# A change to a kernel

A Trainium2 kernel in raw Bass. Each change is traced through the code before it is run; then its result is given, and at the end why.

## The inputs

From the reference program:

~~~python
D_MODEL = 1024
BATCH = 1
SEQ = 2048
DEPTH = 1
DEC_BATCH = 1
DEC_SEQ = 512
PAST_LEN = 128
MIX_WIDTH = D_MODEL
RET_WIDTH = MIX_WIDTH // 2
RET_HEADS = 4
RET_DK = RET_WIDTH // RET_HEADS
RET_DV = RET_WIDTH // RET_HEADS
RET_CHUNK = 128
MLA_HEADS = 8
MLA_D_NOPE = 64
MLA_D_ROPE = 32
MLA_D_V = (MIX_WIDTH - RET_WIDTH) // MLA_HEADS
MLA_Q_LORA = D_MODEL // 4
MLA_KV_LORA = D_MODEL // 8
MLA_BLOCK_Q = 128
N_EXPERTS = 16
EXPERT_FF = D_MODEL
EC_CAPACITY_FACTOR = 2
ROPE_BASE = 10000.0
LN_EPS = 1e-5
RMS_EPS = 1e-6
DN_ALPHA = (2.0 * DEPTH) ** 0.25
DN_BETA = (8.0 * DEPTH) ** -0.25
IN_COLS = 4 * RET_WIDTH + MLA_Q_LORA + MLA_KV_LORA + MLA_D_ROPE
kernel_name = "hymba_retnet_mla_ec_moe_encoder"
_drawn_inputs = setup_inputs
def setup_inputs(seed: int = 0) -> dict:
    key = jax.random.key(seed)
    ks = jax.random.split(key, 24)
    f32 = jnp.float32
    nrm = lambda k, shape, scale: jax.random.normal(k, shape, f32) * scale
    decay_base = jnp.asarray(np.log(2.0 ** (5 + np.arange(RET_HEADS)) - 1.0), f32)
    return {
        "x_prompt": nrm(ks[0], (BATCH, SEQ, D_MODEL), 1.0),
        "x_sample": nrm(ks[1], (DEC_BATCH, DEC_SEQ, D_MODEL), 1.0),
        "w_in": nrm(ks[2], (DEPTH, D_MODEL, IN_COLS), D_MODEL ** -0.5),
        "ret_decay_fwd": decay_base[None] + nrm(ks[3], (DEPTH, RET_HEADS), 0.1),
        "ret_decay_bwd": decay_base[None] + nrm(ks[4], (DEPTH, RET_HEADS), 0.1),
        "ret_gn_w": 1.0 + nrm(ks[5], (DEPTH, RET_WIDTH), 0.01),
        "mla_q_norm_w": 1.0 + nrm(ks[6], (DEPTH, MLA_Q_LORA), 0.01),
        "mla_w_uq": nrm(ks[7], (DEPTH, MLA_Q_LORA, MLA_HEADS * (MLA_D_NOPE + MLA_D_ROPE)), MLA_Q_LORA ** -0.5),
        "mla_kv_norm_w": 1.0 + nrm(ks[8], (DEPTH, MLA_KV_LORA), 0.01),
        "mla_w_ukv": nrm(ks[9], (DEPTH, MLA_KV_LORA, MLA_HEADS * (MLA_D_NOPE + MLA_D_V)), MLA_KV_LORA ** -0.5),
        "mla_out_norm_w": 1.0 + nrm(ks[10], (DEPTH, MLA_HEADS * MLA_D_V), 0.01),
        "w_out": nrm(ks[11], (DEPTH, MIX_WIDTH, D_MODEL), MIX_WIDTH ** -0.5 * DN_BETA),
        "ln1_w": 1.0 + nrm(ks[12], (DEPTH, D_MODEL), 0.01),
        "ln1_b": nrm(ks[13], (DEPTH, D_MODEL), 0.01),
        "w_router": nrm(ks[14], (DEPTH, D_MODEL, N_EXPERTS), D_MODEL ** -0.5),
        "w_gate": nrm(ks[15], (DEPTH, N_EXPERTS, D_MODEL, EXPERT_FF), D_MODEL ** -0.5),
        "w_up": nrm(ks[16], (DEPTH, N_EXPERTS, D_MODEL, EXPERT_FF), D_MODEL ** -0.5),
        "w_down": nrm(ks[17], (DEPTH, N_EXPERTS, EXPERT_FF, D_MODEL), EXPERT_FF ** -0.5 * DN_BETA),
        "ln2_w": 1.0 + nrm(ks[18], (DEPTH, D_MODEL), 0.01),
        "ln2_b": nrm(ks[19], (DEPTH, D_MODEL), 0.01),
    }
def setup_inputs(seed=0):
    import zlib
    import numpy as np
    out = dict(_drawn_inputs(seed))
    spreads = {}
    factors = {'ret_gn_w': 8.0,
     'mla_q_norm_w': 8.0,
     'mla_kv_norm_w': 7.296,
     'mla_out_norm_w': 8.0,
     'ln1_w': 4.835,
     'ln1_b': 5.082,
     'ln2_w': 5.783,
     'ln2_b': 5.681}
    for name, (base, spread) in spreads.items():
        noise = np.random.default_rng([zlib.crc32(name.encode()), seed]).standard_normal(out[name].shape)
        drawn = base * np.exp(spread * noise) if base else spread * noise
        out[name] = __import__('jax').numpy.asarray(drawn.astype(out[name].dtype))
    for name, factor in factors.items():
        out[name] = (out[name] * factor).astype(out[name].dtype)
    return out
~~~

## The kernel

This version passes the check below. Parts that the changes do not touch are left out, as marked.

~~~python
from contextlib import ExitStack
import concourse.bass as bass
from concourse import mybir
F32 = mybir.dt.float32
F32R = mybir.dt.float32r
BF16 = mybir.dt.bfloat16
F16 = mybir.dt.float16
I32 = mybir.dt.int32
ALU = mybir.AluOpType
ACT = mybir.ActivationFunctionType
AX = mybir.AxisListType.X
P = 128
D = 1024
DK = D // P
SEQ_P, SEQ_S = 2048, 512
T = SEQ_P + SEQ_S
NT = T // P
NTP = SEQ_P // P
RH, RD = 4, 128
RW = RH * RD
QL, KVL, KR = 256, 128, 32
LAT = QL + KVL + KR
MH, MN, MV = 8, 64, 64
E, FF = 16, 1024
CAP_P, CAP_S = 2 * SEQ_P // E, 2 * SEQ_S // E
# ... lines 26 to 29 left out
C_ID, C_TRI, C_D1, C_D2 = 0, 128, 256, 384
# ... lines 31 to 34 left out
C_W = C_TOK + 2 * NT
# ... lines 36 to 45 left out
def bc(ap, axis, shape):
    return ap.unsqueeze(axis).to_broadcast(shape)
# ... lines 48 to 71 left out
def setup_phase(c, ctx):
# ... lines 73 to 75 left out
    c.const = ctx.enter_context(nc.sbuf_tensor("const", [P, C_W], F32))
# ... lines 77 to 86 left out
def split_weights(c, ph, name, src, hi, lo, width, n_stage=2):
# ... lines 88 to 90 left out
    rows = src.rearrange("(k p) n -> k p n", p=P)
    def load(sp, first, past):
        for k in range(first, past):
            wait_from_one(sp, lo_made, k - n_stage + 1)
            sp.dma_start(stage[k % n_stage], rows[k]).then_inc(loaded[k % n_stage], 16)
# ... lines 96 to 108 left out
def retention_forward_phase(c):
# ... lines 110 to 112 left out
    with ExitStack() as ph:
        sb = lambda n, s, dt=F32: ph.enter_context(nc.sbuf_tensor(n, s, dt))
# ... lines 115 to 145 left out
        ps = c.psum
        rows = d["x"].rearrange("(t p) n -> t p n", p=P)
# ... lines 148 to 165 left out
        with nc.Block(no_gpsimd_drain=True) as block:
            @block.sync
            def _(sp):
                def load_x(b):
                    sp.dma_start(x[b][:], rows[b]).then_inc(x_in[b], 16)
                def load_rope(b):
                    sp.dma_start(rt[b][:].rearrange("p a n -> p (a n)"), rope_rows[b]).then_inc(rt_in[b], 16)
                sp.dma_start(c.const[:, C_ID:C_ID + P], d["consts"][:, C_ID:C_ID + P]).then_inc(ident_in, 16)
                load_x(0)
                load_w(sp, 0, 5)
                sp.dma_start(c.const[:, C_ID + P:C_W], d["consts"][:, C_ID + P:C_W]).then_inc(const_in, 16)
# ... lines 177 to 181 left out
                def slot(t, b):
# ... lines 183 to 187 left out
                    if not isinstance(t, int) or 0 < t < NT - 1:
                        sp.wait_ge(s["x_turned"], t)
                        sp.wait_ge(s["k_rotated"], t)
                        sp.dma_start(x[1 - b][:], rows[t + 1]).then_inc(x_in[1 - b], 16)
# ... lines 192 to 342 left out
            def _(v):
                steps = [0]
                def step(ins):
                    steps[0] += 1
                    ins.then_inc(ln_steps, 1)
                    v.wait_ge(ln_steps, steps[0])
# ... lines 349 to 363 left out
                def rotate(t, b, bank, out, projected, turning, rotated, last_rotated, last):
                    v.wait_ge(projected, t + 1)
                    v.wait_ge(rt_in[b], t * 8 + (16 if b == 0 else 8))
                    wait_from_one(v, last_rotated, last)
# ... lines 368 to 377 left out
                def slot(t, b):
                    before, now, after = edge(t)
                    o = 1 - b
                    if now:
                        first = isinstance(t, int) and t == 0
                        rotate(t, b, FIRST_BANKS[0] if first else B_Q, q[b], s["q_projected"], s["q_turning"], s["q_rotated"], s["k_rotated"], t)
                        rotate(t, b, FIRST_BANKS[1] if first else B_K, k_[b], s["k_projected"], s["k_turning"], s["k_rotated"], s["q_rotated"], t + 1)
                    if before:
# ... lines 386 to 389 left out
                        v.scalar_tensor_tensor(out=decayed[:], in0=state[o][:], scalar=keep,
                                               in1=bc(c.cd[:, 0, :], 2, [P, RH, RD]), op0=ALU.mult, op1=ALU.mult
# ... lines 392 to 399 left out
                    if now:
# ... lines 401 to 403 left out
                        for f in range(2):
                            ins = v.tensor_tensor(vw[b][:, :, f, :], v_[b][:], bc(c.kw[:, :, f], 2, [P, RH, RD]),
                                                  ALU.mult)
                        ins.then_inc(s["v_weighted"], 1)
                    if before:
                        v.wait_ge(s["crossed"], t)
                        v.tensor_tensor(weighted[:], ps[:, 5, :].rearrange("p (h e) -> p h e", h=RH),
                                        bc(c.qw[:, 0, :], 2, [P, RH, RD]), ALU.mult).then_inc(s["cross_weighted"], 1)
# ... lines 412 to 425 left out
            def _(g):
# ... lines 427 to 430 left out
                def step(ins):
                    steps[0] += 1
                    ins.then_inc(log_steps, 1)
                    g.wait_ge(log_steps, steps[0])
# ... lines 435 to 444 left out
                def make_exponents():
                    pos = lambda j: c.const[:, C_POS + j:C_POS + j + 1]
                    g.wait_ge(const_in, 16)
                    for out, at, direction in ((arg, C_D1, 0), (probs, C_D2, 1)):
                        step(g.tensor_tensor(out[:], bc(c.const[:, at:at + P], 1, [P, RH, P]),
                                             bc(c.lg[:, direction, :], 2, [P, RH, P]), ALU.mult))
# ... lines 451 to 456 left out
def retention_backward_phase(c, latents):
# ... lines 458 to 470 left out
    with ExitStack() as ph:
        sb = lambda n, s, dt=F32: ph.enter_context(nc.sbuf_tensor(n, s, dt))
# ... lines 473 to 531 left out
        ps = c.psum
# ... lines 533 to 536 left out
        at_block = lambda u: slice((3 - u % 4) * P, (4 - u % 4) * P)
# ... lines 538 to 546 left out
        def uq_parts(k, dst):
# ... lines 548 to 550 left out
            for g in range(2):
                hh = h + g
                parts.append((src[:, g, :, 0:MN], dst[:, :, hh * MN:(hh + 1) * MN]))
                for a in range(2):
                    at = 512 + 256 * a + KR * hh
                    parts.append((src[:, g, :, MN + KR * a:MN + KR * (a + 1)], dst[:, :, at:at + KR]))
# ... lines 557 to 563 left out
        def wait_stored(eng, u, what):
            last = pair_no[u, what]
            for b in range(HOMES):
                stores = sum(1 for n in range(last + 1) if home[n] == b)
# ... lines 568 to 582 left out
        with nc.Block(no_gpsimd_drain=True) as block:
            @block.sync
            def _(sp):
# ... lines 586 to 605 left out
                def load_cos_sin(i):
# ... lines 607 to 609 left out
                    cols = slice((NB - 1 - i) * 512, (NB - i) * 512)
# ... lines 611 to 614 left out
                def store_pair(u, what):
                    i, step = preps(u)
                    tb = NB - 1 - i
                    cols = slice(tb * 512, (tb + 1) * 512)
# ... lines 619 to 674 left out
            def _(g):
# ... lines 676 to 680 left out
                KQ, first = MN + KR, slice(0, 512)
# ... lines 682 to 684 left out
                g.dma_start(q_hi[0:MN, first].bitcast(F32), d["qn"][0, 0:MN, first]).then_inc(c.head0_in, 16)
                wait_stored(g, NT + 2, "R")
                g.dma_start(q_hi[MN:KQ, first].bitcast(F32), d["qr"][0, 0:KR, first]).then_inc(c.head0_in, 16)
            @block.tensor
            def _(pe):
# ... lines 690 to 703 left out
                def prepare(u, what):
# ... lines 705 to 714 left out
                    if what == "V":
# ... lines 716 to 718 left out
                        cols = slice(step * P, (step + 1) * P)
                        ins = mm3(pe, out, (ckv_ring[b][0][:, cols], ckv_ring[b][1][:, cols]), wv, True, True)
                    elif what == "K":
                        cols = slice(step * P, (step + 1) * P)
                        ins = mm3(pe, out, (wk[0][:, cols], wk[1][:, cols]), ckv_ring[b], True, True)
                    else:
                        at = step * P if what == "Q" else 512 + (step % 2) * 256 + (step // 2) * P
                        cols = slice(at, at + P)
# ... lines 727 to 729 left out
                def project_first():
                    pe.wait_ge(x_in[0], 32)
                    for k in range(DK):
                        pe.wait_ge(s["w_lo_made"], k + 1)
                        x_k, first, last = (x_hi[0][:, k, :], x_lo[0][:, k, :]), k == 0, k == DK - 1
                        gate_ins = mm3(pe, ps[:, 2, :], x_k, (w_hi[:, k, 0:RW], w_lo[:, k, 0:RW]), first, last)
                        lat_ins = mm3(pe, ps[:, 3, 0:LAT], x_k, (w_hi[:, k, RW:W], w_lo[:, k, RW:W]), first, last)
# ... lines 737 to 855 left out
            def _(v):
# ... lines 857 to 884 left out
                for u in range(LAST):
                    now, before, prep = u < NT, 1 <= u <= NT, u >= PREP0
                    b = u % 2
                    if now:
# ... lines 889 to 892 left out
                        v.tensor_tensor(weighted[:], ps[:, 4, :].rearrange("p (h e) -> p h e", h=RH),
                                        bc(c.qw[:, 1, :], 2, [P, RH, RD]), ALU.mult).then_inc(s["cross_weighted"], 1)
                        keep = c.const[:, C_KEEP + NT + tile(u):C_KEEP + NT + tile(u) + 1]
                        wait_from_one(v, s["state_made"], u)
                        v.scalar_tensor_tensor(out=decayed[:], in0=state[b][:], scalar=keep,
                                               in1=bc(c.cd[:, 1, :], 2, [P, RH, RD]), op0=ALU.mult, op1=ALU.mult
# ... lines 899 to 931 left out
                    if now:
# ... lines 933 to 950 left out
                        for j in range(2):
                            at = QL + KVL + (1 - j) * half
                            ins = v.tensor_tensor(kr_rot2[:, j * half:(j + 1) * half], ps[:, 3, at:at + half],
# ... lines 954 to 996 left out
def key_tile(j):
    return 2 * (j % 8) if j < 32 else NTP + 2 * (j - 32)
# ... lines 999 to 1025 left out
def attention_phase(c, latents):
    nc, d = c.nc, c.d
    ps = c.psum
    c.clear_semaphores()
    KQ = MN + KR
# ... lines 1031 to 1036 left out
    with ExitStack() as ph:
        sb = lambda n, s, dt=F32: ph.enter_context(nc.sbuf_tensor(n, s, dt))
# ... lines 1039 to 1043 left out
        wide = lambda at: at.rearrange("p (z n) -> p z n", z=2)
        added = [wide(latents[4][:, D * b:D * (b + 1)]) for b in range(2)]
        added_up = [latents[4][:, 2 * D:T], sb("added_up1", [P, 512])[:]]
        ones = sb("ones_col", [P, 64])
# ... lines 1048 to 1095 left out
        with nc.Block(no_gpsimd_drain=True) as block:
            @block.sync
            def _(sp):
                def load(h, i):
                    b, w = h % 2, i // 3 if i < 6 else i - 6
                    rows, rot, heads = slice(MN * h, MN * (h + 1)), slice(KR * h, KR * (h + 1)), slice(MV * h, MV * (h + 1))
                    arrived = (hi_in, lo_in)[w][b]
                    if i in (0, 3):
                        sp.dma_start(kT[b][w][0:MN, :].bitcast(F32), d["kn"][w, rows, :]).then_inc(arrived, 16)
                    elif i in (1, 4):
                        sp.dma_start(qT[b][w][0:MN, :].bitcast(F32), d["qn"][w, rows, :]).then_inc(arrived, 16)
# ... lines 1107 to 1130 left out
                load_queries(slice(512, T), rest_in)
# ... lines 1132 to 1165 left out
            def _(pe):
                def unit(n):
# ... lines 1168 to 1177 left out
                    for z in range(2):
                        if qb < 4:
                            qt, kb = 4 * qb + r // 2, 2 * (r % 2) + z
                        else:
                            qt, kb = NTP + 2 * r + z, 4
# ... lines 1183 to 1185 left out
                def score(g, half):
# ... lines 1187 to 1199 left out
                    q_cols = slice(512 * qb, 512 * (qb + 1))
                    rows = slice((key_tile(j) + half) * P, (key_tile(j) + half + 1) * P)
                    ins = mm3(pe, ps[:, 2 * (g % 2) + half, :], (kT[b][0][0:KQ + 1, rows], kT[b][1][0:KQ + 1, rows]),
# ... lines 1203 to 1205 left out
                def mix(g):
                    h, j = g // SLOTS, g % SLOTS
                    b = h % 2
                    first, last = j % 8 == 0, j in (7, 15, 23, 31, 33)
# ... lines 1210 to 1212 left out
                    if first:
                        wait_from_one(pe, s["o_taken"], block_no(g))
                    pe.wait_ge(s["lo_made"], g + 1)
                    for z in range(2):
                        pe.matmul(ps[0:MV + 1, 7, :], vals[b][:, key_tile(j) + z, MV:2 * MV + 1], p_lo[g % 4][:, z, :],
                                  start=first and z == 0, stop=last and z == 1)
                    for z in range(2):
                        ins = pe.matmul(ps[:, 4, :], vals[b][:, key_tile(j) + z, 0:2 * MV], p_hi[g % 4][:, z, :],
                                        start=first and z == 0, stop=last and z == 1)
                    ins.then_inc(s["mixed"], 1)
                def turn_out(n, units):
# ... lines 1224 to 1228 left out
                    for q in range(4):
                        pe.transpose(ps[:, 6, q * (MV + 1):(q + 1) * (MV + 1)], o_b[n % 2][:, q * P:(q + 1) * P],
                                     c.const[0:MV + 1, C_ID:C_ID + MV + 1])
# ... lines 1232 to 1236 left out
                    for q in range(4):
                        at = 4 * (MV + 1) + 2 * q
                        if n < WHOLE:
                            for k in range(3):
                                ins = pe.matmul(ps[:, 6, at:at + 1], pieces[n % 2][k][:, q * P:(q + 1) * P], ones_bf[:, 0:1],
                                                start=k == 0, stop=k == 2)
                        else:
                            ins = pe.matmul(ps[:, 6, at:at + 1], added_up[n % 2][:, q * P:(q + 1) * P], ones[:, 0:1],
# ... lines 1245 to 1298 left out
            def _(g):
                parts = [(ones[:, 0:2], 1.0)]
# ... lines 1301 to 1324 left out
                for k, (g0, h, qb) in enumerate(starts):
                    acc = added[k % 2]
                    for at in range(g0 + 1, last_of[k] + 1):
                        g.wait_ge(s["hi_made"], at + 1)
                        if at == g0 + 1:
# ... lines 1330 to 1334 left out
                        g.tensor_tensor(acc, so_far, p_hi[at % 4].bitcast(F32), ALU.add).then_inc(s["p_added"], 1)
# ... lines 1336 to 1347 left out
            def _(v):
# ... lines 1349 to 1375 left out
                def take_out(n):
# ... lines 1377 to 1392 left out
                    v.tensor_tensor(out[:], out[:], bc(den[:], 2, [P, 4, MV]), ALU.mult).then_inc(s["o_made"], 1)
# ... lines 1394 to 1401 left out
def output_phase(c, aff):
    nc, d, ps = c.nc, c.d, c.psum
    with ExitStack() as ph:
        sb = lambda n, s, dt=F32: ph.enter_context(nc.sbuf_tensor(n, s, dt))
# ... lines 1406 to 1442 left out
        rows = d["x"].rearrange("(t p) n -> t p n", p=P)
# ... lines 1444 to 1460 left out
        with nc.Block(no_gpsimd_drain=True) as block:
            @block.sync
            def _(sp):
# ... lines 1464 to 1466 left out
                def load_x(u, b):
                    sp.dma_start(x[b][:], rows[u]).then_inc(x_in[b], 16)
# ... lines 1469 to 1493 left out
            def _(pe):
# ... lines 1495 to 1501 left out
                def turn_first():
                    for half, done in ((0, "turned_a"), (1, "turned")):
                        if half == 1:
                            pe.wait_ge(s["scaled"], 1)
                        for k in range(4):
                            at = 4 * half + k
                            ins = pe.transpose(ps[:, half, k * P:(k + 1) * P], cat[0][:, at * P:(at + 1) * P], c.ident)
                        ins.then_inc(s[done], 1)
                def project(u, b, half, ks=range(DK)):
                    wait_from_one(pe, s["resid_made"], u - 1)
                    cols = slice(half * 512, (half + 1) * 512)
# ... lines 1513 to 1568 left out
                def project_first():
                    pe.wait_ge(s["lo_a_made"], 1)
                    for k in range(DK):
# ... lines 1572 to 1574 left out
                        for half in range(2):
                            cols = slice(half * 512, (half + 1) * 512)
# ... lines 1577 to 1668 left out
            def _(g):
                g.memset(all_ones[:], 1.0).then_inc(s["router_folded"], 1)
                g.wait_ge(s["const_in"], 80)
                for n in range(2):
                    g.wait_ge(s["router_folded"], 1 + n)
                    g.tensor_tensor(folded[:, n, :, :], router[:], bc(ln_k[:, n, :], 2, [P, DK, E]), ALU.mult
# ... lines 1675 to 1691 left out
            def _(v):
# ... lines 1693 to 1697 left out
                def weigh(u, b):
                    v.wait_ge(s["turned"], u + 1)
                    wait_from_one(v, s["lo_made"], u)
                    v.tensor_tensor(weighted[:], ps[:, 0:2, :].rearrange("p a (k n) -> p (a k) n", k=4),
                                    bc(fw, 2, [P, DK, P]), ALU.mult).then_inc(s["weighted"], 1)
# ... lines 1703 to 1717 left out
                def add_last(half, projected, done):
                    b, cols = LAST % 2, slice(512 * half, 512 * (half + 1))
# ... lines 1720 to 1800 left out
                affv = aff[:].rearrange("p (t e) -> p t e", e=E)
                before, after = (slice(0, LAST), slice(LAST, NT))
                def shift(part, n):
                    width = part.stop - part.start
                    v.tensor_reduce(top[:, part], affv[:, part, :], AX, ALU.max).then_inc(s["top_made"], 1)
                    v.wait_ge(s["top_made"], n)
                    v.tensor_tensor(affv[:, part, :], affv[:, part, :], bc(top[:, part], 2, [P, width, E]), ALU.subtract
                                    ).then_inc(s["shifted"], 1)
                def add_up(part, n):
                    v.wait_ge(s["exped"], n)
                    v.tensor_reduce(total[:, part], affv[:, part, :], AX, ALU.add).then_inc(s["total_made"], 1)
                def last_tile(b):
# ... lines 1813 to 1829 left out
                    v.tensor_tensor(affv, affv, bc(rtotal[:], 2, [P, NT, E]), ALU.mult)
                def weigh_first(half, turned, weighted_done, hi_done, lo_done):
                    ks = slice(4 * half, 4 * half + 4)
                    v.wait_ge(turned, 1)
                    v.tensor_tensor(weighted[:, ks, :], ps[:, half, :].rearrange("p (k n) -> p k n", k=4),
                                    bc(fw[:, ks], 2, [P, 4, P]), ALU.mult).then_inc(weighted_done, 1)
# ... lines 1836 to 1853 left out
def moe_phase(c, slot_no, vals):
    nc, d, ps = c.nc, c.d, c.psum
    CH = 2048
# ... lines 1857 to 1864 left out
    NTZ = NT + 2
    BITS = 30
    PIECE, PIECES_FROM = 256, 12
    ROWS_P = 96
    BIG = 4096.0
    aff = c.aff
    tile_of = lambda t: t if t < NTP else t + 1
    groups = [(0, slice(0, NTP), slice(0, NTP)), (1, slice(NTP, NT), slice(NTP + 1, NT + 1))]
    with ExitStack() as ph:
        sb = lambda n, s, dt=F32: ph.enter_context(nc.sbuf_tensor(n, s, dt))
# ... lines 1875 to 1881 left out
        LO = SL + CAP_S
# ... lines 1883 to 1886 left out
        hot_p, hot_s = sb("hot_p", [P, NTP, CAP_P], BF16), sb("hot_s", [P, NT - NTP, CAP_S], BF16)
# ... lines 1888 to 1900 left out
        left1, left2 = (scratch(NT * E).rearrange("p (t e) -> p t e", e=E) for _ in range(2))
        t1, rank1 = (scratch(NTZ * E).rearrange("p (t e) -> p t e", e=E) for _ in range(2))
        same, row = sb("same", [P, P], F16), sb("same_row", [P, E])
        thr_row = scratch(P)
        thr_wide = scratch(P).bitcast(I32)
        full = sb("full", [P, 2, E])
# ... lines 1907 to 1919 stand in the diff
        HOME = [0, 1, 2, 3, 4, 5, 3, 4, 5, 6, 7, 8, 0, 1, 2, 9, 10, 11, 12, 13, 3, 4, 5]
        xg = halves[5:8]
        last = E - 1
        NB_ROWS, NALL = NT + 3, NT + 6
        NEARLY, NLOADED, NSTEPS = 6, 9, 14
        ADD_SLOT = {(0, 0): 15, (0, 1): 17, (0, 2): 18, (1, 0): 20, (1, 1): 21, (1, 2): 22}
# ... lines 1926 to 1939 left out
        names = ("hi_made lo_made hots_made lists_made listed part_made next_made kept gathered turned "
                 "xT_hi_made xT_lo_made gate_scored up_scored silued h32_made h_hi_made h_lo_made y_scored y_taken y_summed "
                 "scattered sp_passed g_passed aff_laid aff_turned affT_copied constants_set counted compared candidate thr_taken "
                 "thr_spread thr_turned placed ranked masks_made vals_made left_made w_in b_in summed mean_made squared "
                 "rooted eps_made rstd_made weighted o_made part_taken part_added added again_scattered out_scattered rest_cleared").split()
        s = {n: c.sem("e_" + n) for n in names}
        affv = aff[:].rearrange("p (t e) -> p t e", e=E)
# ... lines 1947 to 1953 stand in the diff
            body(0, True)
            with eng.Fori(1, E - 2) as e:
                body(e, True)
            body(E - 2, True)
            body(E - 1, False)
# ... lines 1959 to 1970 left out
        with nc.Block(no_gpsimd_drain=True) as block:
            @block.sync
            def _(sp):
# ... lines 1974 to 1982 left out
                rows = d["acc"].rearrange("(t p) n -> t p n", p=P)
# ... lines 1984 to 1988 left out
                def load_rows(i):
                    if visits(i) > 1:
                        sp.wait_ge(stored[HOME[i]], 16 * (visits(i) - 1))
                    sp.dma_start(row_tile(i), rows[i]).then_inc(x_in[HOME[i]], 16)
# ... lines 1993 to 2021 left out
                for n in range(4, 8):
                    load_chunk(last, n)
                sp.wait_ge(s["scattered"], last * 48)
# ... lines 2025 to 2027 left out
                for n in range(8, 10):
                    load_chunk(last, n)
# ... lines 2030 to 2032 left out
                for n in range(10, 12):
                    load_chunk(last, n)
                for i in (7, 8):
                    store_rows(i)
                for chunk, first, n_rows in ((8, 15, 2), (9, 17, 2), (10, 19, 1)):
                    sp.wait_ge(s["lo_made"], last * CHUNKS + chunk + 1)
                    for i in range(first, first + n_rows):
# ... lines 2040 to 2044 left out
            def _(g):
# ... lines 2046 to 2053 left out
                def last_rows():
                    g.wait_ge(s["scattered"], last * 48)
# ... lines 2056 to 2092 left out
                            wait_apart(g, s["y_taken"], e * 6 + (4 + st), s["g_passed"])
                        else:
                            wait_apart(g, s["y_summed"], e * 2 + 2, s["g_passed"])
                        g.indirect_dma_start(out=d["acc"], out_offset=bass.IndirectOffsetOnAxis(
                            ap=idx[0:n, st:st + 1], axis=0), in_=y[0:n, st, :], in_offset=None, compute_op=ALU.add
                        ).then_inc(s["scattered"], 16)
# ... lines 2099 to 2104 stand in the diff
                                    ).then_inc(s["left_made"], 1)
                gather(0)
                experts(g, body)
            @block.tensor
            def _(pe):
                def make_lists(e):
# ... lines 2111 to 2113 left out
                    for st, n in ST:
                        tiles = range(NTP) if st < 2 else range(NTP, NT)
                        for t in tiles:
                            if isinstance(e, int) and e == 0 and st != 1:
                                pe.wait_ge(s["hots_made"], t + 1)
                            hot = hot_p[:, t, st * P:(st + 1) * P] if st < 2 else hot_s[:, t - NTP, :]
# ... lines 2120 to 2123 left out
                def find_places():
                    pe.wait_ge(s["aff_laid"], 1)
                    for b in range(3):
                        ins = pe.transpose(ps[:, 5, b * P:(b + 1) * P], laid[:, b, :], c.ident)
                    ins.then_inc(s["aff_turned"], 1)
                    for i in range(BITS):
                        pe.wait_ge(s["compared"], i + 1)
                        pe.matmul(ps[:, 0, 0:2], same[:], count[:], start=True, stop=True).then_inc(s["counted"], 1)
# ... lines 2132 to 2147 stand in the diff
                        for first, last in ((0, NTP), (NTP + 1, NT + 1)):
                            for t in range(first, last):
                                ins = pe.matmul(ranks(m)[:, t + 1:last + 1, :], ones[:],
                                                bc(mask[:, m, t, :], 1, [P, last - t, E]), start=False,
                                                stop=t == NT, skip_group_check=True)
                        ins.then_inc(s["ranked"], 1)
# ... lines 2154 to 2167 left out
                def gate_up(e, step):
                    pe.wait_ge(s["lo_made"], e * CHUNKS + (2 * step + 2))
                    for ff in range(2):
# ... lines 2171 to 2175 left out
                        for which, done in ((0, "gate_scored"), (1, "up_scored")):
                            n = 2 * step + which
                            hi, lo = shaped(w_hi[n % 4][:], n), shaped(w_lo[n % 4][:], n)
                            cols = slice(ff * P, (ff + 1) * P)
# ... lines 2180 to 2187 left out
                def down(e, half, more):
# ... lines 2189 to 2191 left out
                    for st, n in ST:
                        for f in range(NF):
# ... lines 2194 to 2197 left out
                            rows = slice(st * P, st * P + n)
                            if st < 2:
                                lo_rows = slice(LO + st * P, LO + st * P + n)
                                ins = mm3(pe, ps[:, Y_BANK[half][st], :], (hT[:, f, rows], hT[:, f, lo_rows]),
                                          (hi[:, f % 4, :], lo[:, f % 4, :]), f == 0, f == NF - 1)
                            else:
                                both = hT[:, f, CAP_P:LO]
                                pe.matmul(ps[:, Y_BANK[half][st], :], both, hi[:, f % 4, :], start=f == 0, stop=False)
                                ins = pe.matmul(ps[:, Y_BANK[half][st], :], both, lo[:, f % 4, :], start=False,
# ... lines 2207 to 2224 left out
                pe.wait_ge(s["rest_cleared"], 1)
                for k in range(12):
                    pe.matmul(ps[:, 1, :], ones[:], stand_in, start=True, stop=True)
# ... lines 2228 to 2231 left out
            def _(a):
# ... lines 2233 to 2238 left out
                def split_affinities():
                    tok = c.const[:, C_TOK:C_TOK + 2 * NT].rearrange("p (t a) -> p t a", a=2)
                    a.wait_ge(s["aff_turned"], 1)
                    a.activation(affT, ps[:, 5, 0:3 * P], ACT.Copy).then_inc(s["affT_copied"], 1)
                    a.activation(vals[:, :, :, 2], affv, ACT.Copy).then_inc(s["vals_made"], 1)
# ... lines 2244 to 2246 left out
                    for k in range(2):
                        a.activation(vals[:, :, :, k], bc(tok[:, :, k], 2, [P, NT, E]), ACT.Copy
# ... lines 2249 to 2254 left out
                def take_y(e, half, st, n):
# ... lines 2256 to 2263 left out
                    cols = slice(512 * half, 512 * (half + 1))
# ... lines 2265 to 2289 left out
                def square(i):
                    a.wait_ge(s["mean_made"], i + 1)
                    a.wait_ge(s["squared"], i)
                    a.activation(squares[0:rows_of(i), :], row_part(i), ACT.Square, bias=negmean(i), accum_out=sumsq(i)
# ... lines 2294 to 2306 left out
                def take_part(half):
                    a.wait_ge(s["y_scored"], last * 6 + 3 * half + 3)
                    a.activation(y_part[:, half, :], ps[P - CAP_S:P, Y_BANK[half][2], :], ACT.Copy,
                                 scale=gate[0:CAP_S, 2:3]).then_inc(s["part_taken"], 1)
                def last_body():
                    for step in range(4):
                        for ff in range(2):
                            f = 2 * step + ff
                            a.wait_ge(s["gate_scored"], last * NF + (f + 1))
                            if f >= 2:
                                a.wait_ge(s["h32_made"], last * NF + (f - 1))
# ... lines 2318 to 2321 left out
                        ahead(last, step, False)
# ... lines 2323 to 2378 left out
            def _(v):
# ... lines 2380 to 2386 left out
                def make_hots(e):
                    wait_from_one(v, s["lists_made"], e)
                    is_first = isinstance(e, int) and e == 0
                    for t in range(NT):
                        if is_first:
                            place = places_0[:, tile_of(t):tile_of(t) + 1]
                        else:
                            place = places[:].rearrange("p t e -> p (t e)")[:, bass.ds(e + tile_of(t) * E, 1)]
                        if t < NTP:
                            ins = v.tensor_scalar(hot_p[:, t, :], iota[:], place, None, ALU.is_equal)
                        else:
                            ins = v.tensor_scalar(hot_s[:, t - NTP, :], iota[:, 0:CAP_S], place, None, ALU.is_equal)
                        if is_first or t == NT - 1:
                            ins.then_inc(s["hots_made"], 1)
                def take_lists(e):
# ... lines 2402 to 2406 left out
                    for rows, sts in ((slice(0, P), slice(0, 2)), (slice(0, CAP_S), slice(2, 3))):
                        part_of = lambda a: listed[rows, sts, a]
                        v.tensor_tensor(idx_next[rows, sts], part_of(0), part_of(1), ALU.add)
                        ins = v.tensor_tensor(part[rows, sts], part_of(3), part_of(4), ALU.add)
                    ins.then_inc(s["part_made"], 1)
                    v.wait_ge(s["part_made"], e + 1)
                    for rows, sts in ((slice(0, P), slice(0, 2)), (slice(0, CAP_S), slice(2, 3))):
                        ins = v.tensor_tensor(gate_next[rows, sts], part[rows, sts], listed[rows, sts, 2], ALU.add)
                    ins.then_inc(s["next_made"], 1)
                def keep_lists(e):
# ... lines 2417 to 2419 left out
                    for rows, sts in ((slice(0, P), slice(0, 2)), (slice(0, CAP_S), slice(2, 3))):
                        if not (isinstance(e, int) and e == last):
                            v.tensor_copy(idx[rows, sts], idx_next[rows, sts])
                        ins = v.tensor_copy(gate[rows, sts], gate_next[rows, sts])
# ... lines 2424 to 2430 left out
                def add_halves(e, half):
                    cols = slice(512 * half, 512 * (half + 1))
# ... lines 2433 to 2475 left out
                def add_rows(half, st, n):
                    cols = slice(512 * half, 512 * (half + 1))
                    part = xg[st][0:n, cols]
                    v.wait_ge(s["y_scored"], last * 6 + 3 * half + st + 1)
# ... lines 2480 to 2486 left out
                def last_body():
                    for step in range(4):
                        for ff in range(2):
                            f = 2 * step + ff
                            hidden(last, f)
# ... lines 2492 to 2494 left out
                        if step == 3:
                            keep_lists(last)
                        make_lo(last, step + 2)
# ... lines 2498 to 2546 left out
                def step(ins):
                    n_placed[0] += 1
                    ins.then_inc(s["placed"], 1)
                    v.wait_ge(s["placed"], n_placed[0])
                def lo_piece(i):
                    n, at = i * PIECE // CH, i * PIECE % CH
                    cols = slice(at, at + PIECE)
                    if at == 0:
                        v.wait_ge(s["hi_made"], n + 1)
                    ins = v.tensor_tensor(w_lo[n][:, cols], raw[n][:, cols], w_hi[n][:, cols].bitcast(F32), ALU.subtract)
                    if at + PIECE == CH:
                        ins.then_inc(s["lo_made"], 1)
                def search():
                    v.tensor_copy(laid[:, 0:2, 0:ROWS_P], aff[:, 0:2 * ROWS_P].rearrange("p (b n) -> p b n", b=2))
                    v.tensor_copy(laid[:, 0:2, ROWS_P:P], aff[:, NTP * E:NT * E].rearrange("p (b n) -> p b n", b=2))
                    v.tensor_copy(laid[:, 2, 0:64], aff[:, 2 * ROWS_P:NTP * E])
# ... lines 2563 to 2568 left out
                    v.tensor_copy(by_expert[0:ROWS_P, 0:6, :], bc(row[0:ROWS_P, :], 1, [ROWS_P, 6, E]))
                    v.tensor_scalar(by_expert[ROWS_P:P, 6:8, :], bc(row[ROWS_P:P, :], 1, [P - ROWS_P, 2, E]),
# ... lines 2571 to 2573 left out
                    for i in range(BITS):
# ... lines 2575 to 2580 left out
                        if PIECES_FROM <= i < PIECES_FROM + 2 * CH // PIECE:
                            lo_piece(i - PIECES_FROM)
                        elif i == 0:
                            v.memset(ones[:], 1.0)
                        elif i == 1:
                            v.tensor_copy(tri[:], c.const[:, C_TRI:C_TRI + P])
# ... lines 2587 to 2593 stand in the diff
                        step(v.tensor_scalar(took[:], ps[:, 0, 0:1], float(CAP_P), float(bit), ALU.is_ge, ALU.mult))
                        if i + 1 < BITS:
                            v.scalar_tensor_tensor(out=cand[:], in0=took[:], scalar=bit >> 1, in1=thr[:],
                                                   op0=ALU.bitwise_or, op1=ALU.bitwise_or).then_inc(s["candidate"], 1)
                    step(v.tensor_tensor(thr[:], thr[:], took[:], ALU.bitwise_or))
                    v.tensor_scalar(thr_wide, bc(thr[:, 0], 1, [P, P]), 0, None, ALU.bitwise_or
# ... lines 2600 to 2627 stand in the diff
                        shape = [P, ts.stop - ts.start, E]
                        t = bc(thr_row[:, ROWS_P * g:ROWS_P * g + E], 1, shape)
                        v.tensor_tensor(mask[:, 0, zs, :], affv[:, ts, :], t, ALU.is_gt)
# ... lines 2631 to 2643 stand in the diff
                    step(ins)
                    for g, ts, zs in groups:
                        ins = v.scalar_tensor_tensor(out=rank1[:, zs, :], in0=rank1[:, zs, :], scalar=-BIG,
                                                     in1=mask[:, 1, zs, :], op0=ALU.add, op1=ALU.mult)
                    step(ins)
                    for g, ts, zs in groups:
                        ins = v.scalar_tensor_tensor(out=places[:, zs, :], in0=t1[:, zs, :], scalar=BIG - 1.0,
                                                     in1=rank1[:, zs, :], op0=ALU.add, op1=ALU.add)
# ... lines 2652 to 2664 left out
def build(nc, shapes, phases=99):
# ... lines 2666 to 2672 left out
    d["acc"] = nc.dram_tensor("acc", (T, D), F32, kind="Internal").ap()
    d["rec"] = nc.dram_tensor("rec", (NT, P, 3 * RW), F32, kind="Internal").ap()
    c = Core(nc, d)
    with ExitStack() as ctx:
# ... lines 2677 to 2690 left out
        if phases >= 4:
            aff, slot_no = (ctx.enter_context(nc.sbuf_tensor(n, [P, NT * E], F32)) for n in ("aff", "slot_no"))
# ... lines 2693 to 2701 left out
def constants():
# ... lines 2703 to 2706 left out
    c[:, C_TRI:C_TRI + P] = p[:, None] <= p[None, :]
# ... lines 2708 to 2710 left out
    keep_f = [0.0 if t in (NTP - 1, NT - 1) else 1.0 for t in range(NT)]
    keep_b = [0.0 if t in (0, NTP) else 1.0 for t in range(NT)]
# ... lines 2713 to 2757 left out
~~~

## The check

Each version is built for the chip and then run in the instruction-level simulator with its race detector on. The run must end, and the outputs must be finite and agree with the reference within bounds. A version can fail by a data race, a semaphore race, a deadlock, NaN or inf, wrong values, a read of memory that it has not written, or a refusal by the build. The simulator fills memory that was never written with NaN and refuses most reads of bytes that still belong to an earlier tile.

## Change 1, to the kernel above

~~~diff
--- before.py
+++ after.py
@@ -1907,13 +1907,18 @@
         ones, tri = sb("ones", [P, P], BF16), sb("tri", [P, P], BF16)
         mask = sb("mask", [P, 2, NTZ, E], BF16)
         places = sb("places", [P, NTZ, E])
-        mask_0, full_0 = sb("mask_0", [P, 2, NTZ], BF16), sb("full_0", [P, 2])
-        part_0, places_0 = sb("part_0", [P, 2, NTZ]), sb("places_0", [P, NTZ])
+        assert NTZ <= 32
         ln_w, ln_b, spare = (rt_scratch[:, D * b:D * (b + 1)] for b in range(3))
         total, negmean, sumsq, root, rstd = (lambda i, n=n: rt_scratch[0:rows_of(i), 3 * D + 32 * n + i:3 * D + 32 * n + i + 1]
                                              for n in range(5))
         eps = rt_scratch[:, 3 * D + 160:3 * D + 161]
         squares = sb("squares", [P, D], BF16)
+        mask_0 = squares[:, 0:64].rearrange("p (m t) -> p m t", m=2)
+        tile_sums, earlier = squares[0:64, 64:64 + P], squares[0:64, 256:320]
+        numbers = squares[:, 512:D].bitcast(F32)
+        full_0, thr_0 = numbers[:, 0:2], numbers[:, 2:4]
+        part_0 = numbers[:, 32:32 + 2 * NTZ].rearrange("p (m t) -> p m t", m=2)
+        places_0 = numbers[:, 128:128 + NTZ]
         halves = [raw[r][:, D * b:D * (b + 1)] for r in range(4) for b in range(2)]
         hot_a, hot_b = (hot_p[:].rearrange("p t n -> p (t n)").bitcast(F32)[:, D * b:D * (b + 1)] for b in range(2))
         buffers = [y[:, b, :] for b in range(3)] + [spare, hot_a, hot_b] + [xe[:, b, :] for b in range(3)] + halves[0:5]
@@ -1947,7 +1952,7 @@
         def ranks(m):
             return ps[:, 2 * m, 0:NTZ * E].rearrange("p (t e) -> p t e", e=E)
         def first_ranks(m):
-            return ps[:, 3 + m, 0:NTZ]
+            return ps[:, 3, 32 * m:32 * m + NTZ]
         def rows_early(e):
             return isinstance(e, int) and e == E - 2
         def experts(eng, body):
@@ -2099,6 +2104,16 @@
                 wait_rows_stored(g)
                 g.memset(xe[CAP_S:P, 2, :], 0.0).then_inc(s["rest_cleared"], 1)
                 g.wait_ge(s["rest_cleared"], 1)
+                g.memset(earlier, 0.0).then_inc(s["rest_cleared"], 1)
+                g.wait_ge(s["rest_cleared"], 2)
+                for at in (0, 32):
+                    rows = slice(at, at + 32)
+                    ins = g.tensor_copy(earlier[rows, at + 1:at + 32], c.const[rows, C_TRI + at:C_TRI + at + 31])
+                ins.then_inc(s["rest_cleared"], 1)
+                g.wait_ge(s["rest_cleared"], 3)
+                for at in (0, 32):
+                    ins = g.memset(earlier[at:at + NTP + 1, at + NTP + 1:at + 32], 0.0)
+                ins.then_inc(s["rest_cleared"], 1)
                 for n in range(2):
                     g.wait_ge(s["vals_made"], 1 + n)
                     g.tensor_tensor((left1, left2)[n][:], (affv, left1)[n], vals[:, :, :, 2 + n], ALU.subtract
@@ -2132,16 +2147,15 @@
                     pe.wait_ge(s["thr_spread"], 1)
                     pe.transpose(ps[:, 7, 0:P], thr_wide.bitcast(F32), c.ident).then_inc(s["thr_turned"], 1)
                     pe.wait_ge(s["masks_made"], 1)
-                    for m in range(2):
-                        pe.matmul(first_ranks(m), tri[:], mask_0[:, m, :], start=True, stop=False, skip_group_check=True)
-                        for first, last in ((0, NTP), (NTP + 1, NT + 1)):
-                            for t in range(first, last):
-                                ins = pe.matmul(first_ranks(m)[:, t + 1:last + 1], ones[:],
-                                                bc(mask_0[:, m, t], 1, [P, last - t]), start=False,
-                                                stop=t == NT, skip_group_check=True)
-                    ins.then_inc(s["ranked"], 1)
+                    both = squares[:, 0:64]
+                    pe.matmul(ps[0:64, 4, 0:P], both, ones[:], start=True, stop=True).then_inc(s["ranked"], 1)
+                    pe.matmul(ps[:, 3, 0:64], tri[:], both, start=True, stop=False, skip_group_check=True)
+                    pe.wait_ge(s["rest_cleared"], 4)
+                    pe.wait_ge(s["masks_made"], 2)
+                    pe.matmul(ps[:, 3, 0:64], tile_sums, earlier, start=False, stop=True, skip_group_check=True
+                              ).then_inc(s["ranked"], 1)
                 def rank_all():
-                    pe.wait_ge(s["masks_made"], 2)
+                    pe.wait_ge(s["masks_made"], 3)
                     for m in range(2):
                         pe.matmul(ps[:, 2 * m, 0:NTZ * E], tri[:], mask[:, m, :, :].rearrange("p t e -> p (t e)"),
                                   start=True, stop=False, skip_group_check=True)
@@ -2587,7 +2601,8 @@
                         elif i == 2:
                             v.tensor_copy(iota[:], c.const[:, C_IOTA:C_IOTA + CAP_P])
                         elif i == 3:
-                            v.memset(mask_0[:], 0.0)
+                            v.memset(mask_0, 0.0)
+                            v.memset(part_0[:, 1, :], 0.0)
                             v.memset(mask[:], 0.0).then_inc(s["constants_set"], 1)
                         v.wait_ge(s["counted"], i + 1)
                         wait_from_one(v, s["thr_taken"], i)
@@ -2600,28 +2615,26 @@
                                     ).then_inc(s["thr_spread"], 1)
                 def find_first_places():
                     v.wait_ge(s["thr_turned"], 1)
-                    step(v.tensor_copy(thr_row, ps[:, 7, 0:P]))
+                    step(v.tensor_copy(thr_0, ps[:, 7, 0:2 * ROWS_P:ROWS_P]))
                     v.wait_ge(s["constants_set"], 1)
                     for g, ts, zs in groups:
-                        t = thr_row[:, ROWS_P * g:ROWS_P * g + 1]
-                        v.tensor_scalar(mask_0[:, 0, zs], affv[:, ts, 0], t, None, ALU.is_gt)
-                        ins = v.tensor_scalar(mask_0[:, 1, zs], affv[:, ts, 0], t, None, ALU.is_equal)
+                        v.tensor_scalar(mask_0[:, 0, zs], affv[:, ts, 0], thr_0[:, g:g + 1], None, ALU.is_gt)
+                        ins = v.tensor_scalar(mask_0[:, 1, zs], affv[:, ts, 0], thr_0[:, g:g + 1], None, ALU.is_equal)
                     ins.then_inc(s["masks_made"], 1)
+                    v.tensor_copy(thr_row, ps[:, 7, 0:P])
                     v.wait_ge(s["masks_made"], 1)
                     v.wait_ge(s["ranked"], 1)
-                    v.scalar_tensor_tensor(out=part_0[:, 0, :], in0=first_ranks(0), scalar=-BIG, in1=mask_0[:, 0, :],
-                                           op0=ALU.add, op1=ALU.mult)
-                    for g, ts, zs in groups:
-                        ins = v.tensor_scalar(full_0[:, g:g + 1], first_ranks(0)[:, zs.stop:zs.stop + 1], -BIG, None, ALU.add)
-                    step(ins)
-                    v.memset(part_0[:, 1, NTP:NTP + 1], 0.0)
-                    v.memset(part_0[:, 1, NT + 1:NTZ], 0.0)
+                    v.tensor_copy(tile_sums, ps[0:64, 4, 0:P]).then_inc(s["masks_made"], 1)
+                    v.wait_ge(s["ranked"], 2)
+                    v.tensor_scalar(full_0, first_ranks(0)[:, NTP:NT + 2:NT + 1 - NTP], -BIG, None, ALU.add)
+                    step(v.scalar_tensor_tensor(out=part_0[:, 0, :], in0=first_ranks(0), scalar=-BIG, in1=mask_0[:, 0, 0:NTZ],
+                                                op0=ALU.add, op1=ALU.mult))
                     for g, ts, zs in groups:
                         ins = v.scalar_tensor_tensor(out=part_0[:, 1, zs], in0=first_ranks(1)[:, zs],
                                                      scalar=full_0[:, g:g + 1], in1=mask_0[:, 1, zs],
                                                      op0=ALU.add, op1=ALU.mult)
                     step(ins)
-                    step(v.scalar_tensor_tensor(out=places_0[:], in0=part_0[:, 0, :], scalar=BIG - 1.0,
+                    step(v.scalar_tensor_tensor(out=places_0, in0=part_0[:, 0, :], scalar=BIG - 1.0,
                                                 in1=part_0[:, 1, :], op0=ALU.add, op1=ALU.add))
                 def mask_all():
                     for g, ts, zs in groups:
@@ -2631,13 +2644,13 @@
                         ins = v.tensor_tensor(mask[:, 1, zs, :], affv[:, ts, :], t, ALU.is_equal)
                     ins.then_inc(s["masks_made"], 1)
                 def find_places():
-                    v.wait_ge(s["masks_made"], 2)
-                    v.wait_ge(s["ranked"], 2)
+                    v.wait_ge(s["masks_made"], 3)
+                    v.wait_ge(s["ranked"], 3)
                     totals = ps[:, 0, NTP * E:NTP * E + 10 * E].rearrange("p (g x) -> p g x", g=2)[:, :, 0:E]
                     v.tensor_copy(full[:], totals)
                     step(v.scalar_tensor_tensor(out=t1, in0=ranks(0), scalar=-BIG, in1=mask[:, 0, :, :],
                                                 op0=ALU.add, op1=ALU.mult))
-                    v.wait_ge(s["ranked"], 3)
+                    v.wait_ge(s["ranked"], 4)
                     for g, ts, zs in groups:
                         shape = [P, zs.stop - zs.start, E]
                         ins = v.tensor_tensor(rank1[:, zs, :], ranks(1)[:, zs, :], bc(full[:, g, :], 1, shape), ALU.add)
~~~

### Trace

1. The diff, hunk by hunk.
- Allocations: `mask_0`, `full_0`, `part_0`, `places_0` become views of `squares` ([128, 1024] bf16), with new views `tile_sums`, `earlier`, `thr_0`.
- `first_ranks(m)`: from banks 3 and 4 to bank 3, columns `32*m` to `32*m + 22`.
- GpSimd: builds `earlier` with a memset, two copies, two memsets; `rest_cleared` gets increments 2, 3, 4.
- PE `find_places`: the matmul loops become three matmuls (bank 4, then bank 3 twice); `ranked` rises twice; waits `rest_cleared` 4 and `masks_made` 2. `rank_all` waits `masks_made` 3.
- Vector `search`, i == 3: memsets of `mask_0` and `part_0[:, 1, :]`.
- Vector `find_first_places`: `thr_0` by a strided PSUM read, `thr_row` copied later without `step`, `tile_sums` copy, one strided `full_0`, two memsets removed.
- Vector `find_places`: waits become `masks_made` 3, `ranked` 3 and 4.

2. Do the views overlap? NT = 20, NTP = 16, NTZ = 22. In bf16 columns: `mask_0` 0:64 on 128 partitions, `tile_sums` 64:192 and `earlier` 256:320 on partitions 0:64. `numbers` is columns 512:1024, byte 1024, 256 fp32 values: `full_0` 0:2, `thr_0` 2:4, `part_0` 32:76, `places_0` 128:150. All are disjoint and 4-byte aligned. The later writer `square(i)` waits on `mean_made`, which belongs to the final layer norm; its lines are left out.

3. Is `earlier` the right matrix? `C_TRI` holds p <= n. For at = 0, `earlier[r, 1 + j] = tri[r, j]`, so `earlier[r, c] = 1` when r < c. For at = 32, rows 32:64, columns 33:64 read constant columns 32:63, so with local indices again r < c. The last memsets zero local rows 0:17 at local columns 17:32. Prompt tiles sit at z = 0..15, sample tiles at z = 17..20. Old code added tile t to columns t+1..16, or t+1..21 for t in 17..20. New: row 0 reaches columns 1..16; row 15 reaches column 16; row 17 reaches 18..31; row 20 reaches 21..31. Columns 22..31 are never read, and rows 16, 21..31 carry zero masks. The values match. Start partitions are 0 and 32, in SBUF.

4. GpSimd ordering. The Trainium skill, "GPSIMD Engine Reference", warns that consecutive Pool instructions are no barrier between cores. The zero fill is closed by `g.wait_ge(s["rest_cleared"], 2)`, the copies by the wait for 3. In each pair only the second instruction increments. The first of a pair writes other partitions than the second, so no access within a pair collides. The at = 0 copy and the at = 0 memset share partitions 0:17, with the at = 32 copy and a wait between them. The first memset of the last pair reaches the PE only through the increment on the second; this leans on the per-core queue order. `c.const` was loaded in the first phase. The existing `pe.wait_ge(s["rest_cleared"], 1)` is met first by the `xe` memset, since `g.wait_ge(s["rest_cleared"], 1)` precedes the second increment.

5. Do the matmuls compute the ranks? First: `both` is [128, 64] stationary, `ones` [128, 128] moving, output `ps[0:64, 4, 0:P]`: row j holds the column sum of mask column j, at most 128, exact in bf16. Second: `tri` times `both` into `ps[:, 3, 0:64]` with `start=True`, the only start in bank 3 among the three matmuls. Third: `tile_sums` [64, 128] stationary and `earlier` [64, 64] moving, both from partition 0, output [128, 64], `start=False`. By the Trainium skill, "PSUM — Partial Sum Buffer", matmuls finish in program order and a matmul without the first flag adds where bits are set; the second matmul set columns 0:64 on all four quadrants. All 64 columns of `both` are written by `v.memset(mask_0, 0.0)`.

6. Semaphore counts. `masks_made`: 1 first masks, 2 `tile_sums`, 3 `mask_all`. `ranked`: 1 bank 4, 2 bank 3, then 3 and 4 from `rank_all` (m = 0, 1). The waits read 1, 2, 3 and 1, 2, 3, 4 accordingly. Chain: Vector masks, PE matmul one, Vector copy, PE matmul three, Vector. No cycle there. GpSimd reaches `rest_cleared` 4 after `wait_rows_stored(g)`; the lines before it are left out. Its waits on `vals_made` come after the new block, so they cannot hold it back.

7. PSUM banks. Vector reads bank 4 after `ranked` 1 while PE writes bank 3: different banks. Vector reads bank 3 only after `v.wait_ge(s["ranked"], 2)`. `ps[:, 7, 0:192:96]` gives columns 0 and 96, as `ROWS_P * g` did, both inside the transposed 0:128. `first_ranks(0)[:, 16:22:5]` gives columns 16 and 21, the two `zs.stop` values. Bank 7 is now read a second time, later; its next writer is left out, and Vector's following increment (`masks_made` 2) comes behind that read in queue order.

8. Is `thr_row` read unguarded? `v.tensor_copy(thr_row, ps[:, 7, 0:P])` carries no increment, and `mask_all` reads it on the same engine. The Trainium skill, "VectorE: DVE Perf Modes", warns that a same-engine read after write needs a semaphore or an intervening operation. Three `step` calls follow in `find_first_places`, each waiting for a later Vector instruction to complete. If `mask_all` is called after that function, as the counts of step 6 require, those waits close it.

9. The moved memset. `v.memset(part_0[:, 1, :], 0.0)` stands before the instruction that raises `constants_set`, and `v.wait_ge(s["constants_set"], 1)` precedes the writes to `mask_0` and `part_0[:, 1, zs]`. Columns 16 and 21 stay zero for the `places_0` sum. The removed memsets carried no waits.

10. Read-after-write inside the new sequence. `thr_0` is stepped before use. `full_0` has no increment, but the next instruction is stepped, and `full_0` is read only after that wait. `mask_0` reads follow `v.wait_ge(s["masks_made"], 1)`. The `tile_sums` copy writes SBUF from PSUM on partitions 0:64, a legal cast. Each instruction takes at most one PSUM tensor input. `places_0` as a view is indexed `[:, tile_of(t):tile_of(t) + 1]`, at most column 20, after its `step`.

11. Weighing. No printed line gives a certain fault: shapes, values and counts agree. The possible faults, in order: an access to `squares` or bank 4 or 7 in left-out lines, then an unstepped write such as `thr_row` or the first memset of the GpSimd pair. The riskiest new access is the third matmul's read of `earlier` and `tile_sums`, closed by `pe.wait_ge(s["rest_cleared"], 4)` and `pe.wait_ge(s["masks_made"], 2)`. The version should pass.

Verdict before the run: it passes the check (chance of passing: 74 in 100).

### Result

The version failed with a data race.

~~~text
RaceCondition: Serialization hazard (Pool instruction with Q7 core 0 writing SBUF partitions 32-47 then Pool instruction with Q7 core 2 writing SBUF partitions 32-47): the earlier instruction is Pool instruction #433 and engine Pool is only synchronized with Pool instructions through #431 when the current instruction issues; two Q7 cores both reading, or both writing, the same 16 SBUF partitions at the same time can corrupt data and hang the Pool engine (seen on trn2 hardware). Make the Pool engine wait for the earlier instruction's completion before it issues the current one.
Earlier instruction:
I-18421 :  PL Memset out=[dt.bfloat16@squares_set+33073:[[1024, 17], [1, 15]]] mode=Const constant=0  update:S[e_rest_cleared]++1
Current instruction:
I-18423 :  PL TensorTensor wait:S[e_vals_made]>=1 out=[dt.float32@rt_scratch_set+1152:[[3272, 128], [1, 320]]] in=[dt.float32@aff_set:[[320, 128], [1, 320]], dt.bfloat16@vals_set+2:[[1600, 128], [5, 320]]] op=AluOpType.subtract  update:S[e_left_made]++1
~~~

## Trying a fix

The earlier instruction, #433, clears `earlier[32:49, 49:64]`: 17 partitions, 15 columns, last of the pair that raises `rest_cleared` to 4. Q7 cores are counted from the operand's start partition, so its core 0 writes partitions 32-47. The current one, the first `left1` subtraction, starts at partition 0, where core 2 owns 32-47. Pool's last wait on its own work is `rest_cleared` 3, which covers the copies, hence "through #431". `vals_made` comes from ScalarE and closes nothing; step 4's queue order does not bind different cores. The change's new memset loop set this off. Pool itself has to wait for 4 before the subtraction; the PE's wait for 4 does not hold Pool. Elsewhere in the block, each pair touches disjoint partitions, and waits 1, 2 and 3 separate its stages.

~~~diff
--- before.py
+++ after.py
@@ -2115,4 +2115,5 @@
                     ins = g.memset(earlier[at:at + NTP + 1, at + NTP + 1:at + 32], 0.0)
                 ins.then_inc(s["rest_cleared"], 1)
+                g.wait_ge(s["rest_cleared"], 4)
                 for n in range(2):
                     g.wait_ge(s["vals_made"], 1 + n)
~~~

The wait makes the last memset complete before any core starts the subtraction. Its four increments all precede it on Pool and need nothing from another engine, so it cannot deadlock. No increment, count or allocation changes, and `pe.wait_ge(s["rest_cleared"], 4)` still holds. The remaining risk is a second fault behind the first: a left-out use of `squares` or of banks 3, 4 or 7. The printed counts and values agree, so passing is likely. Chance of passing: 86 in 100.

The patched version passed the check.

The run confirms that the added wait closes the reported hazard and that no further fault stops the check; the patched version was not run on a chip. It is a cure. It gives up a possible overlap of the last memset with the subtraction.

"need nothing from another engine" goes too far: all four increments stand behind `wait_rows_stored(g)`, whose body is left out. The new wait itself adds no dependence on another engine.

## Why change 1 failed

Two Q7 cores must not both read, or both write, the same 16 partitions at once, whatever the tensors; the rule is the message's. As step 4 cites, consecutive Pool instructions are no barrier between the cores.

Before the change, `g.wait_ge(s["rest_cleared"], 1)` stood between the memset of `xe`, then the last one, and the subtraction. On trn2 such meetings have corrupted data and hung the engine; whether these two meet depends on timing.

The trace in hindsight. Step 4 cited the warning about Q7 cores, then tested only pairs inside the new block and the PE reader: "no access within a pair collides". It never set the last memset against the next Pool instruction. Step 6 passed that place, "Its waits on `vals_made` come after the new block", but asked only about deadlock. Neither asked whether Pool instructions on different tensors need an order.

The printed hunk showed the gap. Increments 1, 2 and 3 of `rest_cleared` each have a `g.wait_ge` behind them, and increment 4 had none.

Step 11's "No printed line gives a certain fault" is false. So is its choice of the third matmul's read as the riskiest new access: the pair that failed is not among its possible faults. The counts of step 6 hold. The unstepped writes that step 11 names, the `thr_row` copy and the first memset of the pair, stand unchanged in the patched version.

To carry over. When a change adds a GpSimd compute instruction, at whatever start partition, check the Pool compute instructions before and after it, including the first one past the new block. If both read, or both write, the same partitions from different start partitions, even in different tensors, look for a wait on the earlier one's completion between them.
